# A change to a kernel

A Trainium2 kernel in Tile. Each change is traced through the code before it is run; then its result is given, and at the end why.

## The inputs

From the reference program:

~~~python
D_MODEL = 1024
BATCH = 1
SEQ = 1024
DEPTH = 1
N_MEM = 256
A_HEADS = 4
A_HEAD_DIM = 64
A_V_DIM = 2 * A_HEAD_DIM
B_GROUPS = ((128, 1), (512, 4), (2048, 16))
B_HEADS_PER_GROUP = 4
B_HEAD_DIM = 128
C_HEADS = 4
C_HEAD_DIM = 128
N_BRANCHES = 3
BRANCH_WIDTH = 512
D_FF = -(-8 * D_MODEL // (3 * 256)) * 256
Q_BLOCK = 128
EPS = 1e-6
ALIBI_MAX_BIAS = 8.0
A_QK_COLS = A_HEADS * 2 * A_HEAD_DIM
A_V_COLS = A_HEADS * A_V_DIM
B_COLS = len(B_GROUPS) * B_HEADS_PER_GROUP * B_HEAD_DIM
C_Q_COLS = C_HEADS * C_HEAD_DIM
IN_SIZES = (A_QK_COLS, A_QK_COLS, A_V_COLS, B_COLS, B_COLS, B_COLS, C_Q_COLS)
D_IN = sum(IN_SIZES)
DEPTH_2 = 2
MEM_LEN = 256
HEAD_DIM = 64
N_MIX_HEADS = D_MODEL // HEAD_DIM
N_MEM_HEADS = 4
N_TOK_HEADS = N_MIX_HEADS - N_MEM_HEADS
TOK_WIDTH = N_TOK_HEADS * HEAD_DIM
MEM_WIDTH = N_MEM_HEADS * HEAD_DIM
MIX_WIDTH = TOK_WIDTH + MEM_WIDTH
Q_LORA = 384
KV_LORA = 256
QK_NOPE = 64
QK_ROPE = 32
V_DIM = HEAD_DIM
QK_DIM = QK_NOPE + QK_ROPE
CONV_W = 4
def setup_inputs(seed=0):
    out = dict(first_inputs(seed))
    for name, value in second_inputs(seed + 1).items():
        if name != "x":
            out[name + "_2"] = value
    return out
def setup_inputs(seed=0):
    import zlib
    import numpy as np
    out = dict(_drawn_inputs(seed))
    spreads = {}
    factors = {'norm_mix': 3.367,
     'b_gate': 8.0,
     'a_q_norm': 5.952,
     'a_k_norm': 6.366,
     'a_lambda_k1': 8.0,
     'a_lambda_q2': 8.0,
     'a_subln': 6.578,
     'b_q_norm': 8.0,
     'b_k_norm': 8.0,
     'mem_norm': 8.0,
     'c_q_norm': 8.0,
     'c_k_norm': 8.0,
     'norm_ffn': 3.95,
     'mem_2': 3.108,
     'mla_q_norm_2': 8.0,
     'mla_w_uq_2': 2.713,
     'mla_kv_norm_2': 8.0,
     'lru_conv_b_2': 6.271,
     'lru_b_rgate_2': 64.0,
     'lru_b_igate_2': 64.0,
     'w_mem_kv_2': 2.995,
     'ln_g_2': 3.972,
     'ln_b_2': 3.506}
    for name, (base, spread) in spreads.items():
        noise = np.random.default_rng([zlib.crc32(name.encode()), seed]).standard_normal(out[name].shape)
        drawn = base * np.exp(spread * noise) if base else spread * noise
        out[name] = __import__('jax').numpy.asarray(drawn.astype(out[name].dtype))
    for name, factor in factors.items():
        out[name] = (out[name] * factor).astype(out[name].dtype)
    return out
~~~

## The kernel

This version passes the check below. Parts that the changes do not touch are left out, as marked.

~~~python
import math
from contextlib import ExitStack, contextmanager
from itertools import chain, islice
import concourse.bass as bass
import concourse.tile as tile
from concourse import mybir
from concourse.masks import make_identity
F32 = mybir.dt.float32
F32R = mybir.dt.float32r
F16 = mybir.dt.float16
I32 = mybir.dt.int32
AF = mybir.ActivationFunctionType
ALU = mybir.AluOpType
AX = mybir.AxisListType
PSUM = bass.MemoryType.PSUM
DRAM = bass.MemoryType.DRAM
P = 128
T = 1024
D = 1024
NTB = T // P
DFF = 2816
EPS = 1e-6
ALPHA = 4.0 ** 0.25
LAMBDA_INIT = 0.8 - 0.6 * math.exp(-0.3 * 0)
SLOPES_A = [2.0 ** (-8.0 * i / 4) for i in range(1, 5)]
SLOPES_B = [2.0 ** (-8.0 * i / 12) for i in range(1, 13)]
DILATION = [1, 4, 16]
MASKED = -(2.0 ** 100)
INV_FREQ = [
    float.fromhex(s)
    for s in (
        "0x1.0000000000000p+0", "0x1.1feb340000000p-1", "0x1.43d1360000000p-2", "0x1.6c310e0000000p-3",
        "0x1.99999a0000000p-4", "0x1.ccab860000000p-5", "0x1.030dc40000000p-5", "0x1.235a720000000p-6",
        "0x1.47ae140000000p-7", "0x1.7089380000000p-8", "0x1.9e7c6e0000000p-9", "0x1.d22a500000000p-10",
        "0x1.0624de0000000p-10", "0x1.26d42c0000000p-11", "0x1.4b96be0000000p-12", "0x1.74eea60000000p-13",
    )
]
def two_pi_parts(n, bits):
    from fractions import Fraction
    two_pi = Fraction(6283185307179586476925286766559005768394, 10 ** 39)
    parts = []
    for i in range(n):
        e = math.floor(math.log2(float(two_pi)))
        q = Fraction(2) ** (e - bits + 1)
        v = (two_pi // q) * q if i < n - 1 else Fraction(float(two_pi))
        parts.append(float(v))
        two_pi -= v
    return parts
def run(*generators):
    for _ in chain(*generators):
        pass
class Kernel:
    def __init__(self, tc, ins, out):
        self.tc, self.nc, self.I, self.out = tc, tc.nc, ins, out
        self.n, self.banks = 0, {}
    BASE = {"wr": 2, "wh": 4, "wl": 4, "st1": 10, "st2": 8, "st4": 8, "st8": 4, "st8i": 1, "st12": 2, "lw": 1}
    PHASES = [
        {"hl": 2, "oa": 1, "bb": 1, "bst": 2, "bcs": 2, "gt": 2},
        {"pe2": 2, "px2": 2},
        {"ct": 2, "hl": 7, "rp": 1, "kr": 2},
        {"e0": 5, "hl": 4, "mv": 2, "av2": 1, "av": 1},
        {"e": 2, "hl": 3, "av2": 1, "av": 1},
        {"u2": 4, "gb": 2, "hl": 1, "lhl": 1, "lt": 2, "bns": 2, "av": 1},
    ]
    MID = [
        {"pa": 9, "pe": 6, "px": 2, "nm": 2, "sq": 2, "ev": 3},
        {"pb": 8, "u": 4, "nm": 2, "ev": 2},
    ]
    BANKS = [
        {"mm": 3, "sc": 2, "tr": 2, "pv": 1},
        {},
        {},
        {"sc": 3, "tr": 2, "pv": 2},
        {"sc": 2, "tr": 2, "pv": 1},
        {"mm": 2, "lp": 1, "lg": 1, "sc": 1, "tr": 1, "pv": 1},
    ]
    @contextmanager
    def phase(self, i):
        with self.tc.tile_pool(name=f"p{i}", bufs=1, reuse_waits="tile") as self.work, self.psum(**self.BANKS[i]):
            self.pools = {
                tag: (pool, n)
                for pool, tags in ((self.base, self.BASE), (self.mid, self.MID[i > 1]), (self.work, self.PHASES[i]))
                for tag, n in tags.items()
            }
            yield
    @contextmanager
    def psum(self, **tags):
        outer = self.banks
        if not tags:
            yield
            return
        with self.tc.tile_pool(name=self.name("ps"), bufs=1, space=PSUM, reuse_waits="tile") as pool:
            self.banks = {**outer, **{tag: (pool, n) for tag, n in tags.items()}}
            for tag in tags:
                self.ps(tag)
            yield
        self.banks = outer
    def name(self, s):
        self.n += 1
        return f"{s}{self.n}"
    def sb(self, tag, shape, dtype=F32):
        pool, bufs = self.pools[tag]
        return pool.tile(list(shape), dtype, name=self.name(tag), tag=tag, bufs=bufs)
    def pa(self, shape=(P, 1024), dtype=F32):
        return self.sb("pa", shape, dtype)
    def pb(self, shape=(P, 1024), dtype=F32):
        return self.sb("pb", shape, dtype)
    def pe(self, shape=(P, 1024), dtype=F32):
        return self.sb("pe", shape, dtype)
    def px(self, shape=(P, 1024), dtype=F32):
        return self.sb("px", shape, dtype)
    def hl(self, heads=0, tag="hl"):
        if heads:
            t = self.sb("hl", (P, 1024), F32R)
            v = t[:, :heads * P].rearrange("p (h i e) -> p h i e", h=heads, i=2)
            return t, v[:, :, 0, :], v[:, :, 1, :]
        t = self.sb(tag, (P, 2, 512), F32R)
        return t, t[:, 0, :], t[:, 1, :]
    def ev(self, shape=(P, 512), dtype=F32):
        return self.sb("ev", shape, dtype)
    def tt(self, name, shape=(P, 8, 512)):
        return self.tp.tile(list(shape), F32R, name=self.name(name), tag="t", bufs=4)
    def th_operand(self, name):
        return [t[:, i:i + 4, :] for t in (self.tt(name), self.tt(name)) for i in (0, 4)]
    def st(self, n):
        return self.sb(f"st{n}", (P, n))
    def ps(self, tag, n=512):
        pool, bufs = self.banks[tag]
        return pool.tile([P, n], F32, name=self.name(tag), tag=tag, bufs=bufs)
    def scratch(self, shape, s="scr"):
        nm = self.name(s)
        return self.dram.tile(list(shape), F32, name=nm, tag=nm)
    def dma(self, out, in_):
        self.nc.sync.dma_start(out=out, in_=in_)
    def split(self, h, l, src, scale=None):
        nc = self.nc
        if scale is None:
            nc.scalar.copy(h, src)
            nc.vector.tensor_sub(l, src, h.bitcast(F32))
        else:
            nc.scalar.activation(out=h, in_=src, func=AF.Copy, scale=scale)
            nc.vector.scalar_tensor_tensor(
                out=l, in0=src, scalar=scale, in1=h.bitcast(F32), op0=ALU.mult, op1=ALU.subtract
            )
    def weights(self, parts, a, b, eng=None):
        n = a * b
        ts = [self.sb(tag, (P, 1024), dt) for tag, dt in (("wr", F32), ("wh", F32R), ("wl", F32R))]
        raw, hi, lo = [t[:, :n].rearrange("p (a b) -> p a b", a=a) for t in ts]
        for dst, src in parts:
            self.dma(dst(raw), src)
        self.nc.scalar.copy(ts[1][:, :n], ts[0][:, :n])
        (eng or self.weight_lo).tensor_tensor(
            out=ts[2][:, :n], in0=ts[0][:, :n], in1=ts[1][:, :n].bitcast(F32), op=ALU.subtract
        )
        return hi, lo
    def slab(self, w, c0, n=128):
        k = w.shape[0] // P
        h, l = self.weights([(lambda t: t, w.rearrange("(k p) m -> p k m", p=P)[:, :, c0:c0 + n])], k, n)
        return [(h[:, i, :], l[:, i, :]) for i in range(k)]
    def pieces(self, w, c0, n, eng=None, order=None):
        k = w.shape[0] // P
        out = {}
        for i in order or range(0, k, 2):
            m = min(2, k - i)
            src = w[i * P:(i + m) * P, c0:c0 + n].rearrange("(k p) m -> p k m", p=P)
            h, l = self.weights([(lambda t: t, src)], m, n, eng)
            out.update({i + j: (h[:, j, :], l[:, j, :]) for j in range(m)})
        return out
    def mm3(self, out, pairs):
        terms = [t for (ah, al), (bh, bl) in pairs for t in ((ah, bh), (ah, bl), (al, bh))]
        self.mmf(out, terms)
    def mmw(self, out, pairs, side, first):
        if not first:
            return self.mm3(out, pairs)
        head, tail = [], []
        for (ah, al), (bh, bl) in pairs:
            head += [(ah, bh), (al, bh) if side else (ah, bl)]
            tail.append((ah, bl) if side else (al, bh))
        self.mmf(out, head + tail)
    def mmf(self, out, pairs, stop=True):
        n = len(pairs)
        for i, (a, b) in enumerate(pairs):
            self.nc.tensor.matmul(out, lhsT=a, rhs=b, start=(i == 0), stop=(stop and i == n - 1))
    def rstd(self, ss, n, d):
        nc = self.nc
        r = self.st(n)
        nc.gpsimd.tensor_scalar(r, ss, 1.0 / d, EPS, op0=ALU.mult, op1=ALU.add)
        nc.gpsimd.tensor_tensor(out=r, in0=r, in1=self.neghalf.to_broadcast([P, n]), op=ALU.pow)
        return r
    def row_rstd(self, x, d):
        ss = self.st(2)
        for i in range(2):
            junk = self.sb("sq", (P, 512))
            self.nc.scalar.activation(
                out=junk[:, :d // 2], in_=x[:, i * d // 2:(i + 1) * d // 2], func=AF.Square, accum_out=ss[:, i:i + 1]
            )
        s1 = self.st(1)
        self.nc.gpsimd.tensor_tensor(out=s1, in0=ss[:, 0:1], in1=ss[:, 1:2], op=ALU.add)
        return self.rstd(s1, 1, d)
    def transpose4(self, srcs, rows=P):
        ps = self.ps("tr")
        for j, s in enumerate(srcs):
            self.nc.tensor.transpose(ps[:rows, j * P:(j + 1) * P], s, self.ident)
        return ps
    def to_fm(self, src, dst, tb):
        for half in range(2):
            ps = self.transpose4([src[:, (half * 4 + j) * P:(half * 4 + j + 1) * P] for j in range(4)])
            v = ps.rearrange("p (c t) -> p c t", c=4)
            h, l = dst(half, tb)
            self.split(h, l, v)
    def constants(self):
        nc, c, I = self.nc, self.cst, self.I
        self.ident = c.tile([P, P], F32, name="ident")
        make_identity(nc, self.ident)
        self.neghalf = c.tile([P, 1], F32, name="neghalf")
        nc.gpsimd.memset(self.neghalf, -0.5)
        self.neg1 = c.tile([P, 1], F32, name="neg1")
        nc.gpsimd.memset(self.neg1, -1.0)
        self.base_e = c.tile([P, 1], F32, name="base_e")
        nc.gpsimd.memset(self.base_e, math.e)
        self.ident_r = c.tile([P, P], F32R, name="ident_r")
        nc.vector.tensor_copy(self.ident_r, self.ident)
        m = self.ev((P, P))
        nc.gpsimd.memset(m, 0.0)
        nc.gpsimd.affine_select(
            out=m, in_=m, pattern=[[-1, P]], compare_op=ALU.is_ge, fill=MASKED, base=0, channel_multiplier=1
        )
        self.mask_r = c.tile([P, P], F32R, name="mask_r")
        nc.vector.tensor_copy(self.mask_r, m)
    def small_constants(self):
        nc, c, I = self.nc, self.cst, self.I
# ... lines 232 to 241 left out
        self.neglam = c.tile([P, 1], F32, name="neglam")
        nc.vector.tensor_sub(self.neglam, ex[:, 1:2], ex[:, 0:1])
        nc.vector.tensor_scalar(self.neglam, self.neglam, LAMBDA_INIT, None, op0=ALU.subtract)
        g = c.tile([P, 6], F32, name="gains")
# ... lines 246 to 250 left out
        self.gk = c.tile([P, 3], F32, name="gk")
# ... lines 252 to 256 left out
        self.g_sub = c.tile([P, 1], F32, name="g_sub")
        self.dma(self.g_sub, I["a_subln"].rearrange("o d -> d o"))
        nc.vector.tensor_scalar(self.g_sub, self.g_sub, 1.0 - LAMBDA_INIT, None, op0=ALU.mult)
        self.hb_gate = c.tile([P, 24], F32, name="hb_gate")
        self.dma(self.hb_gate, I["b_gate"].rearrange("o (c p) -> p (o c)", p=P))
        nc.vector.tensor_scalar(self.hb_gate, self.hb_gate, 0.5, None, op0=ALU.mult)
        self.gains_mla = c.tile([P, 5], F32, name="gains_mla")
        self.dma(self.gains_mla[:, 0:3], I["mla_q_norm_2"].rearrange("o (c p) -> p (o c)", p=P))
        self.dma(self.gains_mla[:, 3:5], I["mla_kv_norm_2"].rearrange("o (c p) -> p (o c)", p=P))
    def rope_tables(self):
        nc, c = self.nc, self.cst
        self.cos = c.tile([P, NTB, 16], F32, name="cos")
        self.sin2 = c.tile([P, NTB, 2, 16], F32, name="sin2")
# ... lines 270 to 291 left out
        sq = self.sb("sq", (P, 512))
# ... lines 293 to 296 left out
        out = self.sb("nm", (P, 512))
# ... lines 298 to 316 left out
    def mem_operands(self):
        gain = self.pa()
        self.dma(gain, self.I["mem_norm"][0:1, :].to_broadcast([P, D]))
        self.mem_op = self.mem_operand(self.I["mem"][0], gain)
        self.mem_op_2 = self.mem_operand(self.I["mem_2"][0], None)
    def mem_kv(self):
        nc, I = self.nc, self.I
# ... lines 324 to 329 left out
                ps = self.ps("mm")
# ... lines 331 to 342 left out
    def mem_kv_2(self):
        I = self.I
        op = self.mem_op_2
        self.mk = [self.scratch([2, 256, 256], "mk") for _ in range(2)]
        self.mv = [self.scratch([256, 4, P], "mv") for _ in range(2)]
        full = slice(0, 256)
        for layer in range(2):
            w = I["w_mem_kv_2"][layer]
            for c in range(2):
                s = self.slab(w, c * P)
                ps = self.ps("mm")
                self.mm3(ps[:, :256], [(s[k], op(k, full)) for k in range(8)])
                t, h, l = self.hl()
                self.split(h[:, :256], l[:, :256], ps[:, :256])
                self.dma(
                    self.mk[layer][:, c * P:(c + 1) * P, :].rearrange("i p t -> p i t"), t[:, :, :256].bitcast(F32)
                )
            s = self.pieces(w, 256, 256)
            for mb in range(2):
                c = slice(mb * P, (mb + 1) * P)
                ps = self.ps("mm")
                self.mmw(ps[:, :256], [(op(k, c), s[k]) for k in range(8)], 1, mb == 0)
                t, h, l = self.hl(4)
                self.split(h, l, ps[:, :256].rearrange("p (h e) -> p h e", h=4))
                self.dma(self.mv[layer][c], t[:, :512].bitcast(F32).rearrange("p (h e) -> p h e", h=4))
    def make_hT(self):
        nc, I = self.nc, self.I
        self.hT = [self.tt("hT", (P, 4, T)) for _ in range(4)]
        gain = self.pa()
        for tb in range(NTB):
            c = slice(tb * P, (tb + 1) * P)
            x = self.pe()
            self.dma(x, I["x"][0, c, :])
            if tb == 0:
                self.dma(gain, I["norm_mix"][0:1, :].to_broadcast([P, D]))
            r = self.row_rstd(x, D)
            xs = self.px()
            nc.vector.scalar_tensor_tensor(out=xs, in0=x, scalar=r, in1=gain, op0=ALU.mult, op1=ALU.mult)
            self.to_fm(xs, lambda half, tb: (self.hT[half][:, :, c], self.hT[2 + half][:, :, c]), tb)
# ... lines 382 to 384 left out
    def hT_lhs(self, k, tb, g):
        out = []
        for t in (self.hT[k // 4], self.hT[2 + k // 4]):
            t = t[:, k % 4, :]
            if g == 0:
                out.append(t[:, tb * P:(tb + 1) * P])
            elif g == 1:
                r, j = tb // 2, tb % 2
                out.append(t.rearrange("p (i r) -> p r i", r=4)[:, r, j * P:(j + 1) * P])
            else:
                out.append(t.rearrange("p (i r) -> p r i", r=8)[:, tb, :])
        return tuple(out)
    def hT_rhs(self, k, th):
        return tuple(t[:, k % 4, th * 512:(th + 1) * 512] for t in (self.hT[k // 4], self.hT[2 + k // 4]))
    def in_proj(self, c0, g, evac, w=None):
        w = w or self.pieces(self.I["w_in"][0], c0, 512)
        for tb in range(NTB):
            ps = self.ps("mm")
            self.mmw(ps, [(self.hT_lhs(k, tb, g), w[k]) for k in range(8)], 1, tb == 0)
            evac(tb, ps)
            yield
    def gates(self):
        nc, I = self.nc, self.I
        self.gate_s = [[self.scratch([P, 512], "gate") for _ in range(2)] for _ in range(24)]
        for c in range(24):
            w = self.slab(I["w_gate"][0], c * P)
            for th in range(2):
                ps = self.ps("mm")
                self.mmw(ps, [(w[k], self.hT_rhs(k, th)) for k in range(8)], 0, th == 0)
                t = self.sb("gt", (P, 512))
                nc.scalar.activation(out=t, in_=ps, func=AF.Tanh, scale=0.5, bias=self.hb_gate[:, c:c + 1])
                self.dma(self.gate_s[c][th], t)
                yield
    def evac_qk(self, dst, nh, hd, scale):
        def f(tb, ps):
            n = self.head_norm(ps, nh, hd)
            tp = self.transpose4([n[:, j * P:(j + 1) * P] for j in range(4)])
            t, h, l = self.hl()
            self.split(h, l, tp, scale=scale)
            for i in range(2):
                self.dma(
                    dst[:, i, :, tb * P:(tb + 1) * P].rearrange("h p t -> p h t"),
                    t[:, i, :].bitcast(F32).rearrange("p (h t) -> p h t", h=4),
                )
        return f
    def evac_v2(self, dst):
        def f(tb, ps):
            t, h, l = self.hl()
            self.split(h, l, ps)
            self.dma(dst[tb * P:(tb + 1) * P], t.bitcast(F32))
        return f
    def evac_v(self, dst):
        def f(tb, ps):
            t = self.ev()
            self.nc.vector.tensor_copy(t, ps)
            self.dma(dst[tb * P:(tb + 1) * P, :], t)
        return f
    def proj_a(self, w0):
        self.aq = self.scratch([4, 2, P, T], "aq")
        self.ak = self.scratch([4, 2, P, T], "ak")
        self.av = self.scratch([T, 2, 512], "av")
        yield from self.in_proj(0, 0, self.evac_qk(self.aq, 8, 64, None), w0)
        yield from self.in_proj(512, 0, self.evac_qk(self.ak, 8, 64, self.gk[:, 0:1]))
        yield from self.in_proj(1024, 0, self.evac_v2(self.av))
    def attn_a(self):
        nc = self.nc
        bias = self.pa((P, 1920), F16)
        for i in range(4):
            w = 480
            it = self.ev((P, w), I32)
            nc.gpsimd.iota(it, pattern=[[1, w]], base=i * w - 896, channel_multiplier=-1)
            ft = self.ev((P, w))
            nc.vector.tensor_copy(ft, it)
            nc.vector.scalar_tensor_tensor(out=ft, in0=ft, scalar=-1.0, in1=ft, op0=ALU.mult, op1=ALU.max)
            nc.scalar.activation(out=bias[:, i * w:(i + 1) * w], in_=ft, func=AF.Copy, scale=SLOPES_A[0])
        for hd in range(4):
            if hd:
                nb = self.pa((P, 1920), F16)
                nc.scalar.activation(out=nb, in_=bias, func=AF.Copy, scale=SLOPES_A[hd] / SLOPES_A[hd - 1])
                bias = nb
            q, k1, k2 = [], [], []
            for c in range(2):
                t = [self.pa(dtype=F32R) for _ in range(3)]
                rows = slice(c * 64, c * 64 + 64)
                for i in range(2):
# ... lines 470 to 475 left out
                k2.append(t[2])
            v = [self.pa((P, 8, P), F32R) for _ in range(2)]
            for i in range(2):
                self.dma(
                    v[i].bitcast(F32), self.av[:, i, hd * P:(hd + 1) * P].rearrange("(k p) e -> p k e", p=P)
                )
            for th in range(2):
                o = self.sb("oa", (P, 4, P))
                for t in range(4):
                    tb = th * 4 + t
                    if t % 2 == 0:
                        pair, scales = [], []
                    es, ls = [], []
                    for c in range(2):
                        s = self.pe()
                        m2 = self.st(2)
                        for hf in range(2):
                            ps = self.ps("sc")
                            cols = slice(hf * 512, hf * 512 + 512)
                            self.mmf(ps, [(q[c][:, tb * P:(tb + 1) * P], k1[c][:, cols]),
                                          (q[c][:, tb * P:(tb + 1) * P], k2[c][:, cols])])
                            b0 = 896 - tb * P + hf * 512
                            nc.vector.tensor_tensor_reduce(
                                out=s[:, cols], in0=ps, in1=bias[:, b0:b0 + 512], op0=ALU.add, op1=ALU.min,
                                scale=1.0, scalar=3.0e38, accum_out=m2[:, hf:hf + 1],
                            )
                        nm = self.st(1)
                        nc.vector.tensor_reduce(out=nm, in_=m2, axis=AX.X, op=ALU.min)
                        l = self.st(1)
                        nc.scalar.activation(out=s, in_=s, func=AF.Exp, scale=-1.0, bias=nm, accum_out=l)
                        es.append(s)
                        ls.append(l)
                    rs = self.st(2)
                    for c in range(2):
                        nc.vector.reciprocal(rs[:, c:c + 1], ls[c])
                    fac = self.st(1)
                    nc.vector.scalar_tensor_tensor(
                        out=fac, in0=ls[0], scalar=rs[:, 1:2], in1=self.neglam, op0=ALU.mult, op1=ALU.mult
                    )
                    nc.vector.scalar_tensor_tensor(
                        out=es[0], in0=es[1], scalar=fac, in1=es[0], op0=ALU.mult, op1=ALU.add
                    )
                    pair.append(es[0])
                    scales.append(rs[:, 0:1])
                    if t % 2:
                        yield from self.pair_pv(pair, v, [(o[:, t - 1 + j, :], scales[j]) for j in range(2)])
                    yield
                sq = self.sb("sq", (P, 4, P))
                nc.scalar.activation(out=sq, in_=o, func=AF.Square)
                ss = self.st(4)
                nc.vector.tensor_reduce(out=ss, in_=sq, axis=AX.X, op=ALU.add)
                r = self.rstd(ss, 4, 128)
                on = self.sb("nm", (P, 4, P))
                nc.vector.tensor_tensor(out=on, in0=o, in1=r.unsqueeze(2).to_broadcast([P, 4, P]), op=ALU.mult)
                tp = self.transpose4([on[:, t, :] for t in range(4)])
                self.store_out(0, hd, th, tp, self.g_sub)
    def pair_pv(self, es, v, outs):
        nc = self.nc
        pv = self.ps("pv")[:, :256]
        for kc in range(0, 8, 2):
            tp = self.transpose4([es[j][:, k * P:(k + 1) * P] for k in (kc, kc + 1) for j in range(2)])
            t = self.px((P, 2, 512), F32R)
            self.split(t[:, 0, :], t[:, 1, :], tp)
            for i in range(2):
                h, l = t[:, 0, i * 256:i * 256 + 256], t[:, 1, i * 256:i * 256 + 256]
                terms = [(v[0][:, kc + i, :], h), (v[1][:, kc + i, :], h), (v[0][:, kc + i, :], l)]
                for j, (a, b) in enumerate(terms):
                    nc.tensor.matmul(pv, lhsT=a, rhs=b, start=(kc + i + j == 0), stop=(kc + i + j == 9))
            if kc < 6:
                yield
        oT = self.ev((P, 256))
        nc.scalar.copy(oT, pv)
        tp = self.transpose4([oT[:, j * P:(j + 1) * P] for j in range(2)])
        for j, (o, scale) in enumerate(outs):
            nc.scalar.activation(out=o, in_=tp[:, j * P:(j + 1) * P], func=AF.Copy, scale=scale)
    def store_out(self, branch, chunk, th, src, scale):
        t, h, l = self.hl()
        self.split(h, l, src, scale=scale)
        self.dma(self.outT[branch][th][:, :, chunk, :], t.bitcast(F32))
    def proj_c(self):
        self.cq = self.scratch([4, 2, P, T], "cq")
        yield from self.in_proj(6144, 0, self.evac_qk(self.cq, 4, 128, None))
    def softmax_rows(self, tiles, e, scale):
        nc = self.nc
        l, r = self.st(4), self.st(4)
        n = 4 // len(tiles)
        for i, ps in enumerate(tiles):
            nm = self.st(4)[:, :n]
            nc.vector.tensor_reduce(
                out=nm, in_=ps.rearrange("p (t k) -> p t k", t=n), axis=AX.X, op=ALU.max, negate=True
            )
            if scale != 1.0:
                nc.vector.tensor_scalar(nm, nm, scale, None, op0=ALU.mult)
            for t in range(n):
                nc.scalar.activation(
                    out=e[:, i * n + t, :], in_=ps[:, t * 256:(t + 1) * 256], func=AF.Exp,
                    scale=scale, bias=nm[:, t:t + 1], accum_out=l[:, i * n + t:i * n + t + 1],
                )
        nc.vector.reciprocal(r, l)
        nc.gpsimd.tensor_tensor(out=e, in0=e, in1=r.unsqueeze(2).to_broadcast([P, 4, 256]), op=ALU.mult)
    def attn_c(self):
        for hd in range(4):
            q = [self.pa(dtype=F32R) for _ in range(2)]
            kv = self.pa((P, 2, 512), F32R)
            kt = kv[:, 0, :].rearrange("p (i k) -> p i k", i=2)
            v = kv[:, 1, :].rearrange("p (k i e) -> p k i e", k=2, i=2)
            for i in range(2):
                self.dma(q[i].bitcast(F32), self.cq[hd, i])
                self.dma(kt[:, i, :].bitcast(F32), self.ckT[:, i, hd, :])
                for kc in range(2):
                    self.dma(v[:, kc, i, :].bitcast(F32), self.cv[kc * P:(kc + 1) * P, i, hd * P:(hd + 1) * P])
            for th in range(2):
                banks = []
                for i in range(2):
                    ps = self.ps("sc")
                    for t in range(2):
                        c = slice((th * 4 + i * 2 + t) * P, (th * 4 + i * 2 + t + 1) * P)
                        self.mm3(ps[:, t * 256:(t + 1) * 256], [((q[0][:, c], q[1][:, c]), (kt[:, 0, :], kt[:, 1, :]))])
                    banks.append(ps)
                e = self.pe((P, 4, 256))
                self.softmax_rows(banks, e, 1.0)
                pv = self.ps("pv")
                for kc in range(2):
                    tp = self.transpose4([e[:, t, kc * P:(kc + 1) * P] for t in range(4)])
                    _, ph, pl = self.hl()
                    self.split(ph, pl, tp)
                    mm = self.nc.tensor.matmul
                    mm(pv, lhsT=v[:, kc, 0, :], rhs=ph, start=(kc == 0), stop=False)
                    mm(pv, lhsT=v[:, kc, 0, :], rhs=pl, start=False, stop=False)
                    mm(pv, lhsT=v[:, kc, 1, :], rhs=ph, start=False, stop=(kc == 1))
                self.store_out(2, hd, th, pv, None)
                yield
    def proj_b(self, g):
        bq, bk, bv = self.scratch([4, P, T], "bq"), self.scratch([4, P, T], "bk"), self.scratch([T, 512], "bv")
        self.bqkv[g] = (bq, bk, bv)
        def qk(dst, scale):
            def f(tb, ps):
                n = self.head_norm(ps, 4, 128)
                tp = self.transpose4([n[:, j * P:(j + 1) * P] for j in range(4)])
                t = self.ev()
                if scale is None:
                    self.nc.scalar.copy(t, tp)
                else:
                    self.nc.scalar.activation(out=t, in_=tp, func=AF.Copy, scale=scale)
                self.dma(
                    dst[:, :, tb * P:(tb + 1) * P].rearrange("h p t -> p h t"), t.rearrange("p (h t) -> p h t", h=4)
                )
            return f
        yield from self.in_proj(1536 + g * 512, g, qk(bq, None))
        yield from self.in_proj(3072 + g * 512, g, qk(bk, self.gk[:, 1:2]))
        yield from self.in_proj(4608 + g * 512, g, self.evac_v(bv))
    def b_distance(self, g):
        nc = self.nc
        var, w = [(1, 256), (2, 256), (1, 128)][g]
        n = var * w
        it = self.ev((P, n), I32)
        pattern, base = [([[0, 1], [1, 256]], -64), ([[-128, 2], [1, 256]], 0), ([[0, 1], [1, 128]], 0)][g]
        nc.gpsimd.iota(it, pattern=pattern, base=base, channel_multiplier=-1)
        tt = self.px((P, 2, 512))
        dist, pen = tt[:, 0, :n], tt[:, 1, :n]
        nc.vector.tensor_copy(dist, it)
# ... lines 637 to 645 left out
    def token_rows(self, ap, g, th):
        if g == 0:
            return ap[th * 512:(th + 1) * 512, :].rearrange("(t p) c -> p t c", p=P)
        if g == 1:
            return ap.rearrange("(j p r) c -> p r j c", p=P, r=4)[:, 2 * th:2 * th + 2]
        return ap.rearrange("(p r) c -> p r c", r=8)[:, 4 * th:4 * th + 4]
    def attn_b(self, g):
# ... lines 653 to 662 left out
        for hd in range(4):
            slope = SLOPES_B[g * 4 + hd] * DILATION[g]
            bias = self.sb("bb", (P, n))
            nc.vector.scalar_tensor_tensor(out=bias, in0=dist, scalar=slope, in1=pen, op0=ALU.mult, op1=ALU.add)
            q, k, v = self.pa(), self.pa(), self.pa((P, 8, P))
            self.dma(q, bq[hd])
            self.dma(k, bk[hd])
# ... lines 670 to 676 left out
            for th in range(2):
                e = self.pe((P, 4, width))
                bank = None
                for t in range(4):
                    tb = th * 4 + t
                    if t % per_bank == 0:
                        bank = self.ps("sc")
                    if g == 0:
                        lo, hi = max(0, tb * P - 64), min(T, tb * P + 192)
# ... lines 686 to 702 left out
                    if w < width:
                        z = e[:, t, 0:64] if off else e[:, t, w:width]
                        nc.gpsimd.memset(z, 0.0)
                pt = self.px((P, 2, 4, P))
                for kc in range(nch):
# ... lines 708 to 713 left out
                pv = self.ps("pv")
# ... lines 715 to 723 left out
                o = self.sb("ev", (P, 4, P))
# ... lines 725 to 740 left out
    def combine_b(self):
        nc = self.nc
        for tb in range(NTB):
            rows = slice(tb * P, (tb + 1) * P)
            s = self.sb("bcs", (P, 3, 4, 2))
            og = []
            for g in range(3):
                self.dma(s[:, g].rearrange("p h s -> p (h s)"), self.b_out[g][1][rows])
            o01, o2 = self.pa((P, 2, 512)), self.ev()
            for g, o in enumerate((o01[:, 0, :], o01[:, 1, :], o2)):
                self.dma(o, self.b_out[g][0][rows])
                og.append(o)
            nm, l = s[:, :, :, 0], s[:, :, :, 1]
            mn = self.st(4)
            nc.vector.tensor_tensor(out=mn, in0=nm[:, 0], in1=nm[:, 1], op=ALU.min)
            nc.vector.tensor_tensor(out=mn, in0=mn, in1=nm[:, 2], op=ALU.min)
            w = self.sb("st12", (P, 3, 4))
            nc.vector.tensor_tensor(out=w, in0=nm, in1=mn.unsqueeze(1).to_broadcast([P, 3, 4]), op=ALU.subtract)
            nc.scalar.activation(out=w, in_=w, func=AF.Exp, scale=-1.0)
            wl = self.sb("st12", (P, 3, 4))
            nc.vector.tensor_tensor(out=wl, in0=w, in1=l, op=ALU.mult)
            den = self.st(4)
            nc.vector.tensor_tensor(out=den, in0=wl[:, 0], in1=wl[:, 1], op=ALU.add)
            nc.vector.tensor_tensor(out=den, in0=den, in1=wl[:, 2], op=ALU.add)
            nc.vector.reciprocal(den, den)
            nc.vector.tensor_tensor(out=w, in0=w, in1=den.unsqueeze(1).to_broadcast([P, 3, 4]), op=ALU.mult)
            v4 = lambda t: t.rearrange("p (h e) -> p h e", h=4)
            for g in range(3):
                eng = nc.gpsimd if g == 2 else nc.vector
                eng.tensor_tensor(
                    out=v4(og[g]), in0=v4(og[g]), in1=w[:, g].unsqueeze(2).to_broadcast([P, 4, P]), op=ALU.mult
                )
            nc.vector.tensor_tensor(out=og[0], in0=og[0], in1=og[1], op=ALU.add)
            nc.vector.tensor_tensor(out=og[0], in0=og[0], in1=og[2], op=ALU.add)
            tp = self.transpose4([og[0][:, j * P:(j + 1) * P] for j in range(4)])
            t, h, lo = self.hl(tag="px")
            self.split(h, lo, tp)
            th, c = tb // 4, slice(tb % 4 * P, (tb % 4 + 1) * P)
            for i in range(2):
                self.dma(
                    self.outT[1][th][:, i, :, c], t[:, i, :].bitcast(F32).rearrange("p (h t) -> p h t", h=4)
                )
            yield
    PE8 = (("pe",) * 4, ("pe", "pe", "pe2", "pe2"))
    def merge_and_out(self):
        nc, I = self.nc, self.I
# ... lines 787 to 810 left out
                    ps = self.ps("mm")
# ... lines 812 to 816 left out
                        acc = self.sb("nm", (P, 512))
# ... lines 818 to 831 left out
                    ps = self.ps("mm")
# ... lines 833 to 843 left out
    def fm_rhs(self, x, k, th):
        t = x[th]
        return t[k // 4][:, k % 4, :], t[2 + k // 4][:, k % 4, :]
    def fm_lhs(self, x, k, tb):
        c = slice(tb % 4 * P, (tb % 4 + 1) * P)
        t = x[tb // 4]
        return t[k // 4][:, k % 4, c], t[2 + k // 4][:, k % 4, c]
    def ffn(self):
        nc, I = self.nc, self.I
# ... lines 853 to 861 left out
                    pg, pu = self.ps("mm"), self.ps("mm")
# ... lines 863 to 881 left out
                ps = self.ps("mm")
# ... lines 883 to 888 left out
    def finish_x(self, x, tb):
        self.dma(self.xres[tb], x)
        hT, c = self.xT[tb // 4], slice(tb % 4 * P, (tb % 4 + 1) * P)
        self.to_fm(x, lambda half, _: (hT[half][:, :, c], hT[2 + half][:, :, c]), tb)
    def fm_proj(self, w, c0, evac, ths=(0, 1), tag="mm"):
        s = self.slab(w, c0)
        for th in ths:
            ps = self.ps(tag)
            self.mmw(ps, [(s[k], self.fm_rhs(self.xT, k, th)) for k in range(8)], 0, th == ths[0])
            evac(th, ps)
            yield
    def gate_2(self, w, c0, cs=range(8), ths=(0, 1), tag="ev"):
        nc = self.nc
        for c in cs:
            def f(th, ps, c=c):
                t = self.sb(tag, (P, 512))
                nc.scalar.activation(out=t, in_=ps, func=AF.Tanh, scale=0.5)
                nc.vector.scalar_tensor_tensor(out=t, in0=t, scalar=1.0, in1=ps, op0=ALU.add, op1=ALU.mult)
                self.dma(self.sg[c][th], t)
            yield from self.fm_proj(w, c0 + c * P, f, ths)
    def q_mem_2(self, w, c0, ths=(0, 1)):
        for c in range(2):
            def f(th, ps, c=c):
                t, h, l = self.hl()
                self.split(h, l, ps)
                self.dma(
                    self.qm[:, c * P:(c + 1) * P, th * 512:(th + 1) * 512].rearrange("i p t -> p i t"), t.bitcast(F32)
                )
            yield from self.fm_proj(w, c0 + c * P, f, ths)
    def stacked_pv(self, es, v, kcs, dst, on_pool=False):
        nc = self.nc
        pv = self.ps("pv")
        for i, (kc, t0) in enumerate(kcs):
            tp = self.ps("tr")
# ... lines 923 to 941 left out
            page, v = self.pb(dtype=F32R), self.sb("nm" if layer else "mv", (P, 2, P), F32R)
# ... lines 943 to 953 left out
            tiles = [self.ps("sc", n * 256) for _ in range(4 // n)]
# ... lines 955 to 964 left out
    Y_ORDER = (6, 7, 0, 1, 2, 3, 4, 5)
# ... lines 966 to 974 left out
            a, b = self.ev(), self.sb("nm", (P, 512))
# ... lines 976 to 980 left out
    def ln_gains(self, layer):
        self.gb = [self.sb("gb", (P, D)) for _ in range(2)]
        for t, k in zip(self.gb, ("ln_g_2", "ln_b_2")):
            self.dma(t, self.I[k][layer:layer + 1, :].to_broadcast([P, D]))
    def mix_u(self, xres, th):
        u = [self.sb("u2" if th else "u", (P, D)) for _ in range(4)]
        for t in range(4):
            self.dma(u[t], xres[th * 4 + t])
        return u
    def mix_w(self, layer, ch):
        return self.pieces(self.I["w_out_2"][layer], ch * 512, 512, self.nc.vector, (6, 0, 2, 4))
    def mix_out(self, w, y, u, th, ch, first, norm=None):
        for t in range(4):
            ps = self.ps("mm")
            c = slice(t * P, (t + 1) * P)
            self.mmw(ps, [((y[k][0][:, c], y[k][1][:, c]), w[k]) for k in self.Y_ORDER], 1, first and t == 0)
            uc = u[t][:, ch * 512:(ch + 1) * 512]
            self.nc.vector.scalar_tensor_tensor(out=uc, in0=uc, scalar=ALPHA, in1=ps, op0=ALU.mult, op1=ALU.add)
            if norm:
                norm(u[t], th * 4 + t)
            yield
    def norm_x(self, u, tb):
        self.layer_norm(u)
        if tb % 4 == 0:
            self.xT[tb // 4] = self.th_operand("xT")
        self.finish_x(u, tb)
    def norm_out(self, u, tb):
        self.layer_norm(u)
        self.dma(self.out[0, tb * P:(tb + 1) * P, :], u)
    def layer_norm(self, u):
        nc = self.nc
        bs = self.sb("bns", (P, 2, nc.vector.BN_STATS_DIM))
        for i in range(2):
            nc.vector.bn_stats(out=bs[:, i, :], in_=u[:, i * 512:(i + 1) * 512])
        mv = self.st(2)
        nc.vector.bn_aggr(out=mv, in_=bs)
        r = self.rstd(mv[:, 1:2], 1, 1.0)
        nc.vector.tensor_scalar(u, u, mv[:, 0:1], r, op0=ALU.subtract, op1=ALU.mult)
        nc.vector.tensor_tensor(out=u, in0=u, in1=self.gb[0], op=ALU.mult)
        nc.gpsimd.tensor_tensor(out=u, in0=u, in1=self.gb[1], op=ALU.add)
    def rope(self, out, x, tb, nh):
        nc = self.nc
        halves = lambda t: t.rearrange("p h (a b) -> p h a b", a=2)
        cos = self.cos[:, tb].unsqueeze(1).unsqueeze(1).to_broadcast([P, nh, 2, 16])
        tmp = self.sb("rp", (P, nh, 32))
        for i in range(2):
            nc.vector.tensor_tensor(
                out=tmp[:, :, i * 16:i * 16 + 16], in0=x[:, :, 16 - i * 16:32 - i * 16],
                in1=self.sin2[:, tb, i].unsqueeze(1).to_broadcast([P, nh, 16]), op=ALU.mult,
            )
        nc.vector.tensor_tensor(out=halves(out), in0=halves(x), in1=cos, op=ALU.mult)
        nc.vector.tensor_tensor(out=out, in0=out, in1=tmp, op=ALU.add)
    def mla_in(self):
        nc, I = self.nc, self.I
# ... lines 1035 to 1043 left out
                    kps = self.ps("tr")
                for t in range(4):
                    tb = th * 4 + t
                    ps = self.ps("mm")
                    self.mmw(ps[:, :n], [(self.fm_lhs(self.xT, k, tb), w[k]) for k in range(8)], 1, tb == 0)
                    sq = self.sb("nm", (P, 512))
# ... lines 1050 to 1073 left out
        nc, I = self.nc, self.I
# ... lines 1075 to 1079 left out
        for pair in range(6):
# ... lines 1081 to 1084 left out
                ps = self.ps("mm")
# ... lines 1086 to 1097 left out
                ps = self.ps("mm")
# ... lines 1099 to 1106 left out
        nc, I = self.nc, self.I
# ... lines 1108 to 1115 left out
                    ps = self.ps("mm")
# ... lines 1117 to 1134 left out
    def mla_attn(self, th):
        nc = self.nc
        nk = 512 * (th + 1)
        for hd in range(12):
# ... lines 1139 to 1155 left out
            for t in range(4):
# ... lines 1157 to 1159 left out
                if th == 1:
                    e0 = t * 512 + t * (t + 1) // 2 * P
                    e = unit[:, e0:e0 + n]
                    ps, off = self.ps("sc", 1024), 0
                else:
                    if t % 2 == 0:
                        ep = self.sb("e0", (P, 2, 512))
                    e = ep[:, t % 2, :]
                    if t != 1:
                        ps = self.ps("sc")
                    off = P if t == 1 else 0
                for lo in range(0, n, 512):
# ... lines 1172 to 1185 left out
                else:
                    nc.gpsimd.tensor_tensor(out=e[:, :n], in0=e[:, :n], in1=r.to_broadcast([P, n]), op=ALU.mult)
                es.append(e)
            self.stacked_pv(
                es, v, [(kc, max(0, kc - 4 * th)) for kc in range(4 * th + 4)],
                self.tok[hd // 2][th][hd % 2 * 64:hd % 2 * 64 + 64, :], True,
            )
            yield
    def lru_constants(self):
        nc, I, c = self.nc, self.I, self.mid
        v6 = lambda ap: ap.rearrange("o (c p) -> p (o c)", p=P)
        self.cw = c.tile([P, 4, 6], F32, name="conv_w")
        for t in range(4):
            self.dma(self.cw[:, t, :], v6(I["lru_conv_w_2"][0, t:t + 1, :]))
        lc = c.tile([P, 6, 6], F32, name="lru_c")
# ... lines 1201 to 1208 left out
        nc.vector.scalar_tensor_tensor(out=a, in0=x, scalar=-1.0, in1=x, op0=ALU.mult, op1=ALU.min)
        nc.gpsimd.tensor_tensor(out=e, in0=self.base_e.to_broadcast([P, 6]), in1=a, op=ALU.pow)
        nc.vector.tensor_scalar(z, e, 2.0, None, op0=ALU.add)
        nc.vector.reciprocal(z, z)
# ... lines 1213 to 1224 left out
        self.u_tail = c.tile([P, 6, 3], F32, name="u_tail")
        nc.vector.memset(self.u_tail, 0.0)
        self.h_tail = c.tile([P, 6], F32, name="h_tail")
        nc.vector.memset(self.h_tail, 0.0)
        self.gw = self.scratch([P, 6, 4, P], "gw")
        for g, k in enumerate(("lru_w_rgate_2", "lru_w_igate_2")):
            raw, h, l = (self.sb("u", (P, 6, P), dt) for dt in (F32, F32R, F32R))
            nc.gpsimd.memset(raw, 0.0)
            for j in range(2):
                b = slice(j * 64, j * 64 + 64)
# ... lines 1235 to 1238 left out
    def lru(self, th):
# ... lines 1240 to 1242 left out
        for c in range(6):
# ... lines 1244 to 1247 left out
            xc, dd, tau, ti, u = page[:, :512], page[:, 512:], taus[:, c % 3, :], page2[:, :512], page2[:, :515]
            gw = self.sb("nm", (P, 4, P), F32R)
            self.dma(gw.bitcast(F32), self.gw[:, c])
            nc.gpsimd.tensor_copy(u[:, 0:3], self.u_tail[:, c, :])
            def f(th, ps):
                nc.scalar.copy(u[:, 3:515], ps)
                nc.scalar.activation(out=xc, in_=ps, func=AF.Identity, scale=self.cw[:, 3, col], bias=self.conv_b[:, col])
            yield from self.fm_proj(w_in, c * P, f, (th,), "lp")
            nc.gpsimd.tensor_copy(self.u_tail[:, c, :], u[:, 512:515])
            for tap in range(3):
                nc.vector.scalar_tensor_tensor(
# ... lines 1259 to 1276 left out
            nc.vector.scalar_tensor_tensor(out=xc, in0=ti, scalar=1.0, in1=xc, op0=ALU.add, op1=ALU.mult)
            nc.gpsimd.tensor_tensor(out=xc, in0=xc, in1=t, op=ALU.mult)
            nc.vector.tensor_scalar(dd, t, -2.0, -1.0, op0=ALU.mult, op1=ALU.add)
            state.append((c, xc, dd, tau, ti))
            if c % 3 == 2:
                nc.scalar.activation(out=taus, in_=taus, func=AF.Sqrt)
                for c2, xc, dd, tau, hs in state:
                    nc.gpsimd.tensor_tensor(out=xc, in0=xc, in1=tau, op=ALU.mult)
                    nc.vector.tensor_tensor_scan(
                        out=hs, data0=dd, data1=xc, initial=self.h_tail[:, c2:c2 + 1], op0=ALU.mult, op1=ALU.subtract
                    )
                    nc.gpsimd.tensor_copy(self.h_tail[:, c2:c2 + 1], hs[:, 511:512])
                    self.dma(self.tok[c2][th], hs)
                state = []
            yield
    def run(self):
        tc, nc = self.tc, self.nc
        pool = lambda name: tc.tile_pool(name=name, bufs=1, reuse_waits="tile")
        with tc.tile_pool(name="dram", bufs=1, space=DRAM) as self.dram, pool("cst") as self.cst, pool("base") as self.base:
            self.outT = [[self.scratch([P, 2, 4, 512], "outT") for _ in range(2)] for _ in range(3)]
            self.bqkv, self.b_out = {}, {}
            with pool("t") as self.tp, ExitStack() as self.shared:
                with pool("mid0") as self.mid:
                    with self.phase(0):
                        self.weight_lo = nc.gpsimd
                        self.constants()
                        w0 = self.make_hT()
                        self.small_constants()
                        run(self.proj_a(w0))
                        self.mem_operands()
                        run(self.proj_c())
                        self.weight_lo = nc.vector
                        self.mem_kv()
                        self.mem_kv_2()
                        self.weight_lo = nc.gpsimd
                        projs = chain(*(self.proj_b(g) for g in range(3)))
                        self.interleave((self.attn_a(), 80), (projs, 72))
                        rest = chain(self.attn_c(), *(self.attn_b(g) for g in range(3)), self.combine_b())
                        self.interleave((rest, 66), (self.gates(), 48))
                    self.shared.enter_context(self.psum(mm=5, tr=3))
                    with self.phase(1):
                        self.weight_lo = nc.vector
                        self.merge_and_out()
                        self.ffn()
                self.weight_lo = nc.gpsimd
                with pool("mid1") as self.mid:
                    self.block_2()
    def interleave(self, *streams):
        live = [[g, n, 0] for g, n in streams]
        while live:
            s = min(live, key=lambda s: s[2] / s[1])
            s[2] += 1
            if next(s[0], self) is self:
                live.remove(s)
    def block_2(self):
        I = self.I
        w0, w1 = I["mla_w_in_2"][0], I["lru_w_in_2"][0]
        halves = lambda n: [[self.scratch([P, 512], n) for _ in range(2)] for _ in range(8)]
        tok0, sg0 = self.tok, self.sg = halves("tok"), halves("sg")
        x0 = self.xres
        with self.phase(2):
            self.rope_tables()
            self.lru_constants()
            cT = self.mla_in()
            self.qm = self.scratch([2, 256, T], "qm")
            gate = self.gate_2(w0, 672)
            fill = chain(self.q_mem_2(w0, 1696), islice(gate, 2))
            self.interleave((self.mla_kv(cT), 28), (fill, 6))
            run(self.mla_q(cT))
        self.shared.close()
        with self.psum(mm=1):
            with self.phase(3):
                run(self.mla_attn(0), self.mem_attn_2(0, 0), self.mem_attn_2(0, 1))
# ... lines 1350 to 1355 left out
        with self.phase(5):
# ... lines 1357 to 1366 left out
            run(self.q_mem_2(w1, 1792, (0,)))
            self.interleave((self.lru(0), 12), (islice(gate, 6), 6), (self.mem_attn_2(1, 0), 4))
            run(self.q_mem_2(w1, 1792, (1,)))
            self.interleave((self.lru(1), 12), (gate, 6), (self.mem_attn_2(1, 1), 4))
            self.ln_gains(1)
            run(self.gate_2(w1, 768, (4, 5), (0,)))
# ... lines 1373 to 1379 left out
_INS = [
# ... lines 1381 to 1387 left out
def kernel(**inputs):
    import numpy as np
    import concourse.bacc as bacc
    from concourse.bass_utils import run_bass_kernel_spmd
    nc = bacc.Bacc("TRN2", target_bir_lowering=False, num_devices=1)
    arrays, aps = {}, {}
    for name in _INS:
        a = np.ascontiguousarray(inputs[name])
        arrays["in_" + name] = a
        aps[name] = nc.dram_tensor("in_" + name, a.shape, mybir.dt.from_np(a.dtype), kind="ExternalInput").ap()
    out = nc.dram_tensor("out_0", (1, T, D), F32, kind="ExternalOutput").ap()
# ... lines 1399 to 1403 left out
~~~

## The check

Each version is built for the chip and then run in the instruction-level simulator with its race detector on. The run must end, and the outputs must be finite and agree with the reference within bounds. A version can fail by a data race, a semaphore race, a deadlock, NaN or inf, wrong values, a read of memory that it has not written, or a refusal by the build. The simulator fills memory that was never written with NaN and refuses most reads of bytes that still belong to an earlier tile. Tile gives a tile its slot at its first write; tiles of one tag take their slots in the order in which the code first writes them, while other ready work may be reordered; a deadlock over slots is found when the kernel is built.

## Change 1, to the kernel above

~~~diff
--- before.py
+++ after.py
@@ -63,11 +63,11 @@
         {"u2": 4, "gb": 2, "hl": 1, "lhl": 1, "lt": 2, "bns": 2, "av": 1},
     ]
     MID = [
-        {"pa": 9, "pe": 6, "px": 2, "nm": 2, "sq": 2, "ev": 3},
+        {"pa": 9, "pe": 5, "px": 3, "nm": 2, "sq": 2, "ev": 3},
         {"pb": 8, "u": 4, "nm": 2, "ev": 2},
     ]
     BANKS = [
-        {"mm": 3, "sc": 2, "tr": 2, "pv": 1},
+        {"mm": 4, "sc": 1, "tr": 2, "pv": 1},
         {},
         {},
         {"sc": 3, "tr": 2, "pv": 2},
~~~

### Trace

1. The diff changes two lines.
 - `MID[0]`: tag `pe` goes from 6 slots to 5 and `px` from 2 to 3. This serves phases 0 and 1, since `self.MID[i > 1]` picks entry 0 for i = 0 and 1.
 - `BANKS[0]`: PSUM tag `mm` goes from 3 banks to 4 and `sc` from 2 to 1. This serves phase 0 only.
 - No shape, index, semaphore or engine is altered.

2. Space. Printed `pe` and `px` tiles default to (P, 1024) F32, 4096 bytes per partition; (P, 2, 512) and (P, 4, 256) are the same size. Before: (6 + 2) × 4096 = 32768 bytes. After: (5 + 3) × 4096 = 32768. SBUF does not grow. PSUM in phase 0: 4 + 1 + 2 + 1 = 8 banks, and the Trainium skill's PSUM page gives 8 banks of 2 KiB per partition. `psum(mm=5, tr=3)` is entered after `phase(0)` closes, so it adds nothing there. Space holds.

3. `sc` with one bank in `attn_a`. Each trip takes `ps = self.ps("sc")`, two matmuls write it, and `tensor_tensor_reduce` on VectorE reads it. The next `hf` takes a new tile whose first matmul waits for that read. Only one tile is needed at a time. It is slower but has no cycle.

4. `sc` with one bank in `attn_c`. Here two tiles are named before either is read: `banks.append(ps)` for i = 0 and 1, then `softmax_rows(banks, e, 1.0)`. Does the second tile wait on something that waits on it? Tile i = 1 needs the readers of tile 0: the `tensor_reduce` into `nm` and two `Exp` activations with i = 0. Those write `nm`, `e[:, 0:2, :]` and `l[:, 0:2]`; none reads tile 1. They sit on VectorE and ScalarE while the waiting matmul is on TensorE, and in `st4` the first writes run nm(0), l, nm(1), r, so nm(0) and l do not need tile 1. Ready work may be taken ahead of the blocked matmul, so tile 0 is freed and the second write goes on.

5. `sc` in `attn_b`: `if t % per_bank == 0: bank = self.ps("sc")`. One bank is used per group, replaced on the next. The readers are in left-out lines; the printed lines show no two banks held together. `mm` with four banks only loosens `in_proj` and `gates`.

6. `pe` with five slots in phase 0. `attn_a`: t = 0 takes two tiles (c = 0, 1); `pair.append(es[0])` holds one and the other ends after the `fac` sum. t = 1 takes two more. The peak is 4 if the dead one is counted, and the held need is 3. `make_hT` holds one x per trip, and `attn_c` and `attn_b` one `e` per trip. Five suffice. The pages of `mem_operand` are left out.

7. `pe` in phase 1. The printed line is `PE8 = (("pe",) * 4, ("pe", "pe", "pe2", "pe2"))`. Counted out: the first row names `pe` four times, the second twice, with `pe2` twice. That is 6 `pe` and 2 `pe2`, eight tiles. `PHASES[1]` has `"pe2": 2` and the old `MID[0]` had `"pe": 6`: both match the table exactly. After the change `pe` has 5.

8. Are all eight alive at once? The table sits directly above `merge_and_out`, whose body is largely left out, so its use is not printed. The name and the count fit one (P, 1024) row block per token block, four per half. If one half's row blocks were released before the next half's began, four `pe` tiles would do for them, with no need of `pe2`. Splitting the second row over two tags, to reach exactly 6 + 2, fits tiles that all stay live until both 512-column chunks of the output have been added.

9. Followed through under that reading. Token blocks 0 to 3 take `pe` slots 1 to 4, block 4 takes slot 5, and block 5 asks for a sixth. A slot is freed only after the last access of an earlier block, in the second chunk's pass. If all eight blocks run through the first chunk before the second, that pass follows the first chunk's work on block 5, through the order of the matmul banks and weight slots. Block 5 then waits for a release that waits on block 5. The third `px` slot cannot help, since slots belong to a tag. Such a cycle over slots is found at build.

10. Weighing. The `sc` cut closes through step 4, and space and phase 0's `pe` use close too. The fault that remains is the sixth `pe` tile of `PE8` against five slots; it would be a slot deadlock in `merge_and_out`, met at the build before any value is computed. The doubt is that the loop nest there is left out, and halves done in turn would merely stall. The forecast is a deadlock.

Verdict before the run: it deadlocks (chance of passing: 20 in 100).

### Result

The version deadlocked.

~~~text
DeadlockException: Deadlock detected!
Tile pe2340_11017 (needed by I-11021, InstDMACopy from kernel.py::134) is waiting for a slot of tag 'pe' of pool 'mid0' (bufs=5); all of that tag's slots are held by pe2335_11008, pe2336_11009, pe2337_11010, pe2338_11011, pe2339_11016.
Tile ev2375_11130 (needed by I-11131, InstDMACopy from kernel.py::134) is waiting for a slot of tag 'ev' of pool 'mid0' (bufs=3); all of that tag's slots are held by ev2359_11059, ev2365_11082, ev2370_11105.
Tile pe22555_11980 (needed by I-11984, InstDMACopy from kernel.py::134) is waiting for a slot of tag 'pe2' of pool 'p1' (bufs=2); all of that tag's slots are held by pe22341_11018, pe22342_11019.
Tile px22560_11991 (needed by I-11995, InstDMACopy from kernel.py::134) is waiting for a slot of tag 'px2' of pool 'p1' (bufs=2); all of that tag's slots are held by px22345_11026, px22346_11027.
Tile mm2396_11211 (needed by I-11212, InstMatmult from kernel.py::183) is waiting for a slot of tag 'mm' of pool 'ps2331' (bufs=5); all of that tag's slots are held by mm2364_11069, mm2374_11117, mm2380_11140, mm2385_11163, mm2390_11188.
Tile wh2404_11254 (needed by I-11257, InstTensorCopy from kernel.py::151) is waiting for a slot of tag 'wh' of pool 'base' (bufs=4); all of that tag's slots are held by wh2362_11064, wh2378_11135, wh2394_11206, wh2399_11229.
Tile wr2414_11299 (needed by I-11302, InstDMACopy from kernel.py::134) is waiting for a slot of tag 'wr' of pool 'base' (bufs=2); all of that tag's slots are held by wr2403_11253, wr2409_11276.
If the tiles on a line above must be live at the same time, raise bufs= for their tag or give some of them another tag.
  line 1399, in kernel: with tile.TileContext(nc, schedule_with_timeline_sim=True) as tc:
~~~

## Trying a fix

Step 7 found this fault. On the message's first line `pe2340` is the sixth `pe` tile of `PE8`; with bufs=5, `pe2335` to `pe2339` hold every slot. The other lines queue behind it. The sixth tile needs a slot, and the slot that the change gave `px` can supply it.

~~~diff
--- before.py
+++ after.py
@@ -782,5 +782,5 @@
                 )
             yield
-    PE8 = (("pe",) * 4, ("pe", "pe", "pe2", "pe2"))
+    PE8 = (("pe",) * 4, ("pe", "px", "pe2", "pe2"))
     def merge_and_out(self):
         nc, I = self.nc, self.I
~~~

`PE8` now asks for five `pe`, one `px` and two `pe2`, matching five `pe` slots. All three tags hold 4096-byte tiles, so SBUF does not grow; a sixth `pe` slot would add 4096 bytes to a nearly full budget. The risk is `px` use in left-out lines of `merge_and_out` or `ffn`. The old kernel passed with two `px` slots, and two remain beside the long-lived tile, so a pass is likely. Chance of passing: 84 in 100.

The patched version passed the check.

The run confirms that five `pe`, one `px` and two `pe2` tiles serve `PE8`; the patched version was not run on a chip. The patch cures the fault and keeps both changed lines. It gives up the spare `px` slot while that tile is live. "The other lines queue behind it", "a nearly full budget" and the 4096 bytes of the `pe2` tiles were guesses resting on left-out lines. The `sc` cut was not run alone.

## Why change 1 failed

The rule that decides the case is in the message: tiles of one tag that must be live together need that many slots, and a slot of another tag does not count. The table `PE8` fixes the demand at six. Before the change, `"pe": 6` in `MID[0]` and `"pe2": 2` in `PHASES[1]` met it exactly. Which later read keeps the five tiles held is in left-out lines of `merge_and_out`.

On a chip. The build stops while the instructions are being ordered, so no program exists and nothing reaches a chip.

The trace in hindsight. No step needs correcting on the verdict. Step 7 decided it by counting six `pe` and two `pe2`. Step 2's 4 + 1 + 2 + 1 = 8 banks and 8 × 4096 = 32768 bytes also recount.

Steps 8 and 9 rested on left-out lines of `merge_and_out`. The first result settles that five tiles stay held while the sixth waits, which removes the doubt that halves done in turn would merely stall.

No tile of tag `sc` appears in the message, and the patched version passes with one `sc` bank, in line with steps 3 to 5.

To carry over. When slots are moved from one tag to another at equal bytes, count the tiles that each phase sharing the pool keeps live under the reduced tag, including names taken from a table such as `PE8`; a slot gained by another tag does not replace the one lost unless a tile is moved to that tag as well.
